# A change to a kernel

A Trainium2 kernel in Tile. Each change is traced through the code before it is run; then its result is given, and at the end why.

## The inputs

From the reference program:

~~~python
D_MODEL = 1024
BATCH = 1
SEQ = 512
DEPTH = 1
N_MIXERS = 2
NORM_EPS = 1e-6
ADA_STD = 0.5
MLA_HEADS = 8
Q_LORA = 256
KV_LORA = 256
QK_NOPE = 128
QK_ROPE = 64
V_HEAD = 128
ROPE_THETA = 10000.0
Q_BLOCK = 128
MLA_SCALE = (QK_NOPE + QK_ROPE) ** -0.5
MLA_IN_DIM = Q_LORA + KV_LORA + QK_ROPE
SSM_INNER = 2 * D_MODEL
SSM_HEAD_DIM = 64
SSM_HEADS = SSM_INNER // SSM_HEAD_DIM
SSM_GROUPS = 8
SSM_HPG = SSM_HEADS // SSM_GROUPS
SSM_STATE = 128
SSM_CONV = 4
SSM_CONV_DIM = SSM_INNER + 2 * SSM_GROUPS * SSM_STATE
SSM_IN_DIM = SSM_INNER + SSM_CONV_DIM + SSM_HEADS
SSM_CHUNK = 128
N_EXPERTS = 32
TOP_K = 4
EXPERT_FF = D_MODEL
SWIGLU_LIMIT = 7.0
SWIGLU_ALPHA = 1.702
MOE_BLOCK = 256
kernel_name = "hybrid_mla_ssd_moe_adaln"
~~~

The reference program's inputs, by name, type and shape:

~~~text
x: float32 [1, 512, 1024]
c: float32 [1, 1024]
positions: int32 [1, 512]
w_mod: float32 [1, 1024, 6144]
b_mod: float32 [1, 6144]
g_mix_norm: float32 [1, 1024]
g_ffn_norm: float32 [1, 1024]
mla_w_in: float32 [1, 1024, 576]
mla_g_q: float32 [1, 256]
mla_g_kv: float32 [1, 256]
mla_w_q_up: float32 [1, 256, 1536]
mla_w_kv_up: float32 [1, 256, 2048]
mla_w_out: float32 [1, 1024, 1024]
ssm_w_in: float32 [0, 1024, 6176]
ssm_conv_w: float32 [0, 4, 4096]
ssm_conv_b: float32 [0, 4096]
ssm_dt_bias: float32 [0, 32]
ssm_a_log: float32 [0, 32]
ssm_d: float32 [0, 32]
ssm_g_norm: float32 [0, 2048]
ssm_w_out: float32 [0, 2048, 1024]
moe_w_router: float32 [1, 1024, 32]
moe_b_router: float32 [1, 32]
moe_w_gate_up: float32 [1, 32, 1024, 2048]
moe_b_gate_up: float32 [1, 32, 2048]
moe_w_down: float32 [1, 32, 1024, 1024]
moe_b_down: float32 [1, 32, 1024]
g_final: float32 [1024]
~~~

## The kernel

This version passes the check below.

~~~python
import math
from contextlib import ExitStack
import numpy as np
import concourse.bass as bass
import concourse.tile as tile
from concourse import mybir
from concourse._compat import with_exitstack
FT = mybir.dt.float32
FR = mybir.dt.float32r
BF = mybir.dt.bfloat16
I32 = mybir.dt.int32
U32 = mybir.dt.uint32
AF = mybir.ActivationFunctionType
OP = mybir.AluOpType
PSUM = bass.MemoryType.PSUM
DRAM = bass.MemoryType.DRAM
S, D, H = 512, 1024, 8
NT, KD = S // 128, D // 128
E, K, F = 32, 4, 1024
EPS = 1e-6
SCALE = 192 ** -0.5
MAGIC = 12582912.0
NB = E + 16
NEXP = E
RING1, RING2, NH, NL, AHEAD = 6, 4, 4, 3, 3
C_ID, C_MASK, C_TRI, C_DUP, C_SELC, C_SELS, C_INVF = 0, 128, 256, 384, 512, 1024, 1536
NCONST = 1544
def constants():
    c = np.zeros((128, NCONST), np.float32)
    p = np.arange(128)
    c[:, C_ID:C_ID + 128] = np.eye(128)
    c[:, C_MASK:C_MASK + 128] = np.where(p[:, None] >= p[None, :], 0.0, -1e30)
    c[:, C_TRI:C_TRI + 128] = p[:, None] < p[None, :]
    c[:, C_DUP:C_DUP + 128] = p[:, None] % 64 == p[None, :] % 64
    for b in range(4):
        sel = p[:, None] == 32 * b + p[None, :] % 32
        c[:, C_SELC + 128 * b:C_SELC + 128 * (b + 1)] = sel
        c[:, C_SELS + 128 * b:C_SELS + 128 * (b + 1)] = np.where(p[None, :] % 64 < 32, -1.0, 1.0) * sel
    inv = np.float32(1.0) / (10000.0 ** (np.arange(0, 64, 2) / 64)).astype(np.float32)
    c[:, C_INVF] = inv[p % 32]
    return c
def pieces(v, quanta):
    out = []
    for q in quanta:
        h = math.floor(v / 2.0 ** q) * 2.0 ** q
        out.append(h)
        v -= h
    return out + [v]
@with_exitstack
def trunk(ctx, tc, a, out, dbg=None):
    nc = tc.nc
    V, A, PE, G, SY = nc.vector, nc.scalar, nc.tensor, nc.gpsimd, nc.sync
    dbg = dbg or {}
    pool = lambda st, name, bufs=1, **kw: st.enter_context(tc.tile_pool(name=name, bufs=bufs, **kw))
    const = pool(ctx, "const")
    ring = pool(ctx, "ring", RING1)
    dram = pool(ctx, "dram", space=DRAM)
    ctx.enter_context(tc.manual_schedule())
    def split(src, hi, lo):
        A.activation(hi, src, AF.Copy)
        V.tensor_tensor(lo, src, hi.bitcast(FT), OP.subtract)
    def mm3(ps, w, x, start, stop):
        PE.matmul(ps, w[0], x[0], start=start, stop=False)
        PE.matmul(ps, w[0], x[1], start=False, stop=False)
        PE.matmul(ps, w[1], x[0], start=False, stop=stop)
    def rsqrt(st, name, v):
        n = v.shape[1]
        y = st.tile([128, n], FT, name=name + "y")
        t = st.tile([128, n], FT, name=name + "t")
        V.tensor_scalar(y.bitcast(I32), v.bitcast(I32), 1, None, op0=OP.logical_shift_right)
        V.tensor_scalar(y.bitcast(I32), y.bitcast(I32), -1.0, float(0x5f3759df), op0=OP.mult, op1=OP.add)
        for i in range(4):
            V.tensor_tensor(t, y, y, OP.mult)
            V.scalar_tensor_tensor(t, t, -0.5, v, op0=OP.mult, op1=OP.mult)
            V.scalar_tensor_tensor(v if i == 3 else y, t, 1.5, y, op0=OP.add, op1=OP.mult)
    cst = const.tile([128, 512], FT, name="cst")
    ident = cst[:, C_ID:C_ID + 128]
    ones = const.tile([128, 1], FT, name="ones")
    identb = const.tile([128, 128], BF, name="identb")
    maskb = const.tile([128, 128], BF, name="maskb")
    cond = const.tile([128, KD], FT, name="cond")
    brow = const.tile([128, E], FT, name="brow")
    G.dma_start(brow, a["rows"][:, 6144:6176].to_broadcast([128, E]))
    x1d, h2d, gt2d = dram.tile([S, D], FT, name="x1d"), dram.tile([S, D], FT, name="h2d"), dram.tile([1, D], FT, name="gt2d")
    accd = dram.tile([S + 128, D], FT, name="accd")
    ph1 = ExitStack()
    ab = ExitStack()
    abp = pool(ab, "abp", side="right")
    p1 = pool(ph1, "p1")
    w1 = pool(ph1, "w1", 2)
    q1 = pool(ph1, "q1", 2, space=PSUM)
    q1l = pool(ph1, "q1l", space=PSUM)
    SY.dma_start(cst, a["consts"][:, :512])
    ct = p1.tile([128, KD], FT, name="ct")
    G.dma_start(ct, a["ct"])
    xt = p1.tile([128, NT, D], FT, name="xt")
    for t in range(NT):
        SY.dma_start(xt[:, t], a["x"][t * 128:(t + 1) * 128])
    sel = p1.tile([128, NCONST - 512], FT, name="sel")
    G.dma_start(sel, a["consts"][:, 512:])
    pos = p1.tile([128, 128], I32, name="pos")
    for b in range(4):
        G.dma_start(pos[32 * b:32 * b + 32], a["positions"][:, 128 * b:128 * (b + 1)].to_broadcast([32, 128]))
    small = p1.tile([128, 28], FT, name="small")
    G.dma_start(small, a["small"])
    bT, gmix, gq, gkv = small[:, 0:16], small[:, 16:24], small[:, 24:26], small[:, 26:28]
    V.memset(ones, 1.0)
    V.tensor_copy(identb, ident)
    V.tensor_copy(maskb, cst[:, C_MASK:C_MASK + 128])
    A.activation(cond, ct, AF.Silu)
    def mod_load(g, k):
        w = ring.tile([128, 2048], FT, name="ring")
        SY.dma_start(w, a["w_mod"][k * 128:(k + 1) * 128, g * 2048:(g + 1) * 2048])
        return w
    def mod_step(acc, w, k):
        if k == 0:
            V.tensor_scalar(acc, w, cond[:, 0:1], None, op0=OP.mult)
        else:
            V.scalar_tensor_tensor(acc, w, cond[:, k:k + 1], acc, op0=OP.mult, op1=OP.add)
    ss = p1.tile([128, NT], FT, name="ss")
    junk = p1.tile([128, D], FT, name="junk")
    acc = p1.tile([128, 2048], FT, name="acc0")
    w_in = []
    mw = [mod_load(0, k) for k in range(2)]
    for t in range(NT):
        A.activation(junk, xt[:, t], AF.Square, accum_out=ss[:, t:t + 1])
    V.tensor_scalar(ss, ss, 1.0 / D, EPS, op0=OP.mult, op1=OP.add)
    rsqrt(p1, "rx", ss)
    xnT = p1.tile([128, KD, S], FT, name="xnT")
    for t in range(NT):
        if t % 2 == 0:
            mod_step(acc, mw[t // 2], t // 2)
        xn = w1.tile([128, D], FT, name="xn")
        A.activation(xn, xt[:, t], AF.Copy, scale=ss[:, t:t + 1])
        for g in range(2):
            pt = q1.tile([128, 4, 128], FT, name="pt")
            for k in range(4):
                PE.transpose(pt[:, k], xn[:, (4 * g + k) * 128:(4 * g + k + 1) * 128], ident)
            A.activation(xnT[:, 4 * g:4 * g + 4, t * 128:(t + 1) * 128], pt, AF.Copy)
    for k in range(2, KD):
        w = mod_load(0, k)
        mod_step(acc, w, k)
    for g in range(3):
        w = ring.tile([128, 2048], FT, name="ring")
        n = 3 if g < 2 else 2
        SY.dma_start(w[:, :n * 640].rearrange("p (k c) -> p k c", k=n),
                     a["w_in"][g * 384:g * 384 + n * 128].rearrange("(k p) c -> p k c", p=128))
        w_in += [w[:, i * 640:(i + 1) * 640] for i in range(n)]
    pm = p1.tile([128, 16], FT, name="pm")
    for g in range(4):
        pt = q1.tile([128, 4, 128], FT, name="pt")
        for k in range(4):
            PE.transpose(pt[:, k], acc[:, (4 * g + k) * 128:(4 * g + k + 1) * 128], ident)
        V.tensor_reduce(pm[:, 4 * g:4 * g + 4], pt, axis=mybir.AxisListType.X, op=OP.add)
    m0 = p1.tile([128, 16], FT, name="m0")
    V.tensor_tensor(m0, pm, bT, OP.add)
    V.scalar_tensor_tensor(m0[:, 8:16], m0[:, 8:16], 1.0, gmix, op0=OP.add, op1=OP.mult)
    r = p1.tile([128, 128], FT, name="ang")
    n1 = p1.tile([128, 128], FT, name="n1")
    n2 = p1.tile([128, 128], FT, name="n2")
    big = 4096.0 * 2.0 * math.pi
    cs = pieces(big, (8, 1, -6, -13, -20))
    ds = pieces(2.0 * math.pi, (-9, -21))
    lim = 3.1415925
    rot = []
    step = lambda f, *x, **kw: rot.append(lambda: f(*x, **kw))
    ts = lambda o, i, c0, c1, **kw: step(V.tensor_scalar, o, i, c0, c1, **kw)
    sub = lambda o, n, c: step(V.scalar_tensor_tensor, o, n, -c, r, op0=OP.mult, op1=OP.add)
    step(V.tensor_copy, r, pos)
    ts(r, r, sel[:, C_INVF - 512:C_INVF - 511], None, op0=OP.mult)
    ts(n1, r, 1.0 / big, MAGIC, op0=OP.mult, op1=OP.add)
    ts(n1, n1, MAGIC, None, op0=OP.subtract)
    for c in cs[:3]:
        sub(r, n1, c)
    sub(n2, n1, big - sum(cs[:3]))
    ts(n2, n2, 0.5 / math.pi, MAGIC, op0=OP.mult, op1=OP.add)
    ts(n2, n2, MAGIC, None, op0=OP.subtract)
    for n, c in ((n2, ds[0]), (n1, cs[3]), (n1, cs[4]), (n2, ds[1]), (n1, cs[5]), (n2, ds[2])):
        sub(r, n, c)
    ts(r, r, lim, -lim, op0=OP.min, op1=OP.max)
    ts(n1, r, -1.0, None, op0=OP.mult)
    step(V.tensor_tensor, n1, n1, r, OP.max)
    ts(n1, n1, -1.0, math.pi / 2, op0=OP.mult, op1=OP.add)
    step(A.activation, n2, r, AF.Sin)
    step(A.activation, n1, n1, AF.Sin)
    pl = [q1l.tile([128, S], FT, name=f"lat{m}") for m in range(5)]
    for k in range(KD):
        wH = w1.tile([128, 640], FR, name="wH")
        wL = w1.tile([128, 640], FR, name="wL")
        split(w_in[k], wH, wL)
        hf = w1.tile([128, S], FT, name="hf")
        hH = w1.tile([128, S], FR, name="hH")
        hL = w1.tile([128, S], FR, name="hL")
        V.tensor_scalar(hf, xnT[:, k], m0[:, 8 + k:9 + k], m0[:, k:k + 1], op0=OP.mult, op1=OP.add)
        A.activation(hH, xnT[:, k], AF.Identity, scale=m0[:, 8 + k:9 + k], bias=m0[:, k:k + 1])
        V.tensor_tensor(hL, hf, hH.bitcast(FT), OP.subtract)
        for m in range(5):
            c = slice(m * 128, (m + 1) * 128)
            mm3(pl[m], (wH[:, c], wL[:, c]), (hH, hL), k == 0, k == KD - 1)
        for f in rot[:4]:
            f()
        del rot[:4]
    CC = abp.tile([128, S], FT, name="CC")
    SS = abp.tile([128, S], FT, name="SS")
    for src, c, dst in ((n1, C_SELC, CC), (n2, C_SELS, SS)):
        pt = q1.tile([128, 4, 128], FT, name="pt")
        for b in range(4):
            PE.matmul(pt[:, b], sel[:, c - 512 + b * 128:c - 512 + (b + 1) * 128], src, start=True, stop=True)
        A.activation(dst, pt.rearrange("p a b -> p (a b)"), AF.Copy)
    latH = abp.tile([128, 4, S], FR, name="latH")
    latL = abp.tile([128, 4, S], FR, name="latL")
    sq = [p1.tile([128, S], FT, name=f"sq{m}") for m in range(4)]
    for m in (2, 3, 0, 1):
        A.activation(sq[m], pl[m], AF.Square)
        if m < 2:
            A.activation(latH[:, m], pl[m], AF.Copy, scale=gq[:, m:m + 1])
        if m % 2:
            V.tensor_tensor(sq[m], sq[m - 1], sq[m], OP.add)
    rl = abp.tile([128, 8], FT, name="rl")
    for i in (1, 0):
        pt = q1.tile([128, 4, 128], FT, name="pt")
        for t in range(NT):
            PE.transpose(pt[:, t], sq[2 * i + 1][:, t * 128:(t + 1) * 128], ident)
        V.tensor_reduce(rl[:, 4 * i:4 * i + 4], pt, axis=mybir.AxisListType.X, op=OP.add)
        V.scalar_tensor_tensor(latL[:, i], pl[i], gq[:, i:i + 1], latH[:, i].bitcast(FT), op0=OP.mult, op1=OP.subtract)
    V.tensor_scalar(rl, rl, 1.0 / 256, EPS, op0=OP.mult, op1=OP.add)
    rsqrt(p1, "rl", rl)
    sq_scale = abp.tile([128, NT], FT, name="sq_scale")
    V.tensor_scalar(sq_scale, rl[:, 0:4], SCALE, None, op0=OP.mult)
    kr = p1.tile([128, S], FT, name="kr")
    V.tensor_tensor(kr[0:64], pl[4][0:64], CC[0:64], OP.mult)
    V.tensor_tensor(kr[64:128], pl[4][64:128], SS[64:128], OP.mult)
    pb = q1.tile([128, 4, 128], FT, name="pt")
    for t in range(NT):
        PE.matmul(pb[:, t], rl[:, 4 + t:5 + t].to_broadcast([128, 128]), ident, start=True, stop=True)
    rb = w1.tile([128, S], FT, name="rb")
    A.activation(rb, pb.rearrange("p a b -> p (a b)"), AF.Copy)
    for m in range(2, 4):
        ln = w1.tile([128, S], FT, name="ln")
        V.scalar_tensor_tensor(ln, pl[m], gkv[:, m - 2:m - 1], rb, op0=OP.mult, op1=OP.mult)
        split(ln, latH[:, m], latL[:, m])
    pk = q1.tile([128, 4, 128], FT, name="pt").rearrange("p a b -> p (a b)")
    PE.matmul(pk, cst[:, C_DUP:C_DUP + 128], kr, start=True, stop=True)
    krH = abp.tile([128, S], FR, name="krH")
    krL = abp.tile([128, S], FR, name="krL")
    split(pk, krH, krL)
    if "latH" in dbg:
        SY.dma_start(dbg["latH"], latH.bitcast(FT))
        SY.dma_start(dbg["latL"], latL.bitcast(FT))
        SY.dma_start(dbg["krH"], krH.bitcast(FT))
        SY.dma_start(dbg["krL"], krL.bitcast(FT))
        SY.dma_start(dbg["rl"], rl)
        SY.dma_start(dbg["CC"], CC)
        SY.dma_start(dbg["SS"], SS)
    ph1.close()
    hd = ExitStack()
    op_ = ExitStack()
    opool = pool(op_, "opool")
    p2 = pool(hd, "p2")
    w2 = pool(hd, "w2", 2)
    qS = pool(hd, "qS", 3, space=PSUM)
    qP = pool(hd, "qP", 2, space=PSUM)
    qT_ = pool(hd, "qT", 2, space=PSUM)
    qO = pool(hd, "qO", 1, space=PSUM)
    oH = opool.tile([128, H, S], FR, name="oH")
    oL = opool.tile([128, H, S], FR, name="oL")
    pT = [[p2.tile([128, 1408], FR, name=f"pT{i}{j}") for j in range(2)] for i in range(2)]
    for i in range(2):
        for j in range(2):
            V.memset(pT[i][j][:, 896:1024].bitcast(U32), 0)
    zero = oL[:, 6:8].rearrange("p a b -> p (a b)").bitcast(FT)
    V.memset(zero, 0.0)
    for t in range(NT + 1):
        G.dma_start(accd[t * 128:(t + 1) * 128], zero)
    PB_AT = (0, 128, 384, 768)
    PT_AT = (0, 512, 1152, 1024)
    NS = (256, 256, 384, 512)
    QN, QR, QW, KN, VV = 0, 256, 384, 512, 768
    up, vS, qrS, hs = {}, {}, {}, {}
    def load_up(p):
        raw = ring.tile([128, 2, 1024], FT, name="ring")
        SY.dma_start(raw, a["up"][p].rearrange("(k p) c -> p k c", p=128))
        wH = p2.tile([128, 2, 1024], FR, name="upH")
        wL = p2.tile([128, 2, 1024], FR, name="upL")
        for c in (slice(QR, KN), slice(QN, QR), slice(KN, VV), slice(VV, 1024)):
            split(raw[:, :, c], wH[:, :, c], wL[:, :, c])
        up[p] = (wH, wL)
    def project(ps, p, c, m):
        wH, wL = up[p]
        for k in range(2):
            mm3(ps, (wH[:, k, c:c + 128], wL[:, k, c:c + 128]), (latH[:, m + k], latL[:, m + k]), k == 0, k == 1)
    def rope_q(p):
        po = qP.tile([128, S], FT, name="prod")
        project(po, p, QR, 0)
        t1 = p2.tile([128, S], FT, name="t1")
        V.tensor_tensor(t1, po, CC, OP.mult)
        pw = qP.tile([128, S], FT, name="prod")
        project(pw, p, QW, 0)
        t2 = p2.tile([128, S], FT, name="t2")
        V.tensor_tensor(t2, pw, SS, OP.mult)
        V.tensor_tensor(t1, t1, t2, OP.add)
        qrS[p] = (p2.tile([128, S], FR, name="qrH"), p2.tile([128, S], FR, name="qrL"))
        split(t1, *qrS[p])
    def values(p):
        wH, wL = up[p]
        vS[p] = (p2.tile([128, NT, 256], FR, name="vH"), p2.tile([128, NT, 256], FR, name="vL"))
        for g in range(2):
            ps = qP.tile([128, 2, 256], FT, name="prod")
            for j in range(2):
                t = slice((2 * g + j) * 128, (2 * g + j + 1) * 128)
                for k in range(2):
                    mm3(ps[:, j], (latH[:, 2 + k, t], latL[:, 2 + k, t]), (wH[:, k, VV:], wL[:, k, VV:]), k == 0, k == 1)
            split(ps, vS[p][0][:, 2 * g:2 * g + 2], vS[p][1][:, 2 * g:2 * g + 2])
    def queries_keys(h):
        p, j = divmod(h, 2)
        qk = []
        for c, m, n in ((QN, 0, "q"), (KN, 2, "k")):
            ps = qP.tile([128, S], FT, name="prod")
            project(ps, p, c + 128 * j, m)
            x = (w2.tile([128, S], FR, name=n + "H"), w2.tile([128, S], FR, name=n + "L"))
            split(ps, *x)
            qk.append(x)
        hs[h] = qk
    PB, RS = {}, {}
    def scores(h):
        p, j = divmod(h, 2)
        (qH, qL), (kH, kL) = hs[h]
        r = slice(64 * j, 64 * j + 64)
        qrH, qrL = qrS[p]
        pb = w2.tile([128, 1280], FT, name="pb")
        mx = w2.tile([128, 3, NT], FT, name="mx")
        PB[h] = pb
        for i in range(NT):
            b = slice(i * 128, i * 128 + 128)
            n, m = NS[i], (i + 1) * 128
            ps = qS.tile([128, S], FT, name="s")
            mm3(ps[:, :n], (qH[:, b], qL[:, b]), (kH[:, :n], kL[:, :n]), True, False)
            mm3(ps[:, :n], (qrH[r, b], qrL[r, b]), (krH[r, :n], krL[r, :n]), False, False)
            PE.matmul(ps[:, b], identb, maskb, start=False, stop=True)
            V.tensor_reduce(mx[:, 0, i:i + 1], ps[:, :m], axis=mybir.AxisListType.X, op=OP.max)
            V.scalar_tensor_tensor(mx[:, 1, i:i + 1], mx[:, 0, i:i + 1], -1.0, sq_scale[:, i:i + 1], op0=OP.mult, op1=OP.mult)
            A.activation(pb[:, PB_AT[i]:PB_AT[i] + m], ps[:, :m], AF.Exp, bias=mx[:, 1, i:i + 1], scale=sq_scale[:, i:i + 1],
                         accum_out=mx[:, 2, i:i + 1])
        RS[h] = mx
    def normalise(h):
        mx, pb = RS[h], PB[h]
        V.reciprocal(mx[:, 2], mx[:, 2])
        for i in range(NT):
            m = (i + 1) * 128
            b = slice(PB_AT[i], PB_AT[i] + m)
            A.activation(pb[:, b], pb[:, b], AF.Copy, scale=mx[:, 2, i:i + 1])
    def turn(h):
        pb, (tH, tL) = PB[h], pT[h % 2]
        for g in ((0,), (1,), (3, 2)):
            ps = qT_.tile([128, S], FT, name="pt")
            n = 0
            for j in g:
                for i in range(j, NT):
                    PE.transpose(ps[:, n:n + 128], pb[:, PB_AT[i] + j * 128:PB_AT[i] + (j + 1) * 128], ident)
                    n += 128
            c = PT_AT[g[0]]
            split(ps[:, :n], tH[:, c:c + n], tL[:, c:c + n])
    def mix(h):
        p, j = divmod(h, 2)
        (vH, vL), (tH, tL) = vS[p], pT[h % 2]
        ps = qO.tile([128, S], FT, name="o")
        d = slice(128 * j, 128 * j + 128)
        for kb, q0, c in ((0, 0, 0), (1, 128, 512), (2, 256, 1152), (3, 256, 896)):
            n = S - q0
            mm3(ps[:, q0:], (vH[:, kb, d], vL[:, kb, d]), (tH[:, c:c + n], tL[:, c:c + n]), kb == 0, kb == 3)
        split(ps, oH[:, h], oL[:, h])
    macc = {}
    modr = {}
    def mod_parts():
        for g in (1, 2):
            macc[g] = abp.tile([128, 2048], FT, name="macc")
            for k in range(KD):
                w = mod_load(g, k)
                for n in range(2):
                    c = slice(n * D, (n + 1) * D)
                    mod_step(macc[g][:, c], w[:, c], k)
                    yield
            if g == 1:
                mod_row(0)
                mod_row(1)
                yield
    more = mod_parts()
    def fill(n):
        for _ in range(n):
            next(more, None)
    def mod_row(i):
        row = opool.tile([128, D], FT, name=f"modr{i}") if i < 3 else [p2.tile([128, 512], FT, name=n) for n in ("t1", "t2")]
        for n in range(2):
            c = slice(n * 512, (n + 1) * 512)
            r = row[:, c] if i < 3 else row[n]
            G.dma_start(r, a["rows"][:, i * D + n * 512:i * D + (n + 1) * 512].to_broadcast([128, 512]))
            ps = qP.tile([128, 512], FT, name="prod")
            PE.matmul(ps, ones.to_broadcast([128, 128]), macc[1 + i // 2][:, i % 2 * D + n * 512:i % 2 * D + (n + 1) * 512], start=True, stop=True)
            V.tensor_tensor(r, ps, r, OP.add)
            if i == 3:
                G.dma_start(gt2d[:, c], r[0:1])
        modr[i] = row
    load_up(0)
    rope_q(0)
    queries_keys(0)
    fill(1)
    scores(0)
    values(0)
    fill(1)
    for h in range(H):
        if h + 1 < H:
            if h % 2:
                load_up((h + 1) // 2)
                rope_q((h + 1) // 2)
                fill(1)
            normalise(h)
            queries_keys(h + 1)
            fill(1)
            turn(h)
            fill(1)
            scores(h + 1)
            fill(1)
            mix(h)
            fill(1)
            if h % 2:
                values((h + 1) // 2)
        else:
            normalise(h)
            turn(h)
            fill(99)
            mix(h)
            mod_row(2)
            mod_row(3)
    if "oH" in dbg:
        SY.dma_start(dbg["oH"], oH.bitcast(FT))
        SY.dma_start(dbg["oL"], oL.bitcast(FT))
    hd.close()
    ab.close()
    again = dict(reuse_waits="tile")
    r4s = ExitStack()
    r4 = pool(r4s, "r4", side="right", **again)
    p3s = ExitStack()
    p3 = pool(p3s, "p3", **again)
    w3 = pool(p3s, "w3", 2, **again)
    q3y = pool(p3s, "q3y", 2, space=PSUM, **again)
    q3t = pool(p3s, "q3t", 2, space=PSUM, **again)
    q3l = pool(p3s, "q3l", 1, space=PSUM, **again)
    tl = lambda name, *s, dt=FT: r4.tile([128, *s], dt, name=name)
    bc = lambda x, *s: x.to_broadcast([128, *s])
    AX = mybir.AxisListType.X
    NP = NT * K
    wr = p3.tile([128, KD, E], FT, name="wr")
    G.dma_start(wr, a["w_router"].rearrange("(k p) e -> p k e", p=128))
    g2 = p3.tile([128, D], FT, name="g2")
    G.dma_start(g2, a["rows"][:, 4096:5120].to_broadcast([128, D]))
    iota = tl("iota", 128)
    G.iota(iota, pattern=[[1, 128]], base=0, channel_multiplier=0, allow_small_or_imprecise_dtypes=True)
    tokid = tl("tokid", NT, K)
    G.iota(tokid, pattern=[[128, NT], [0, K]], base=-512, channel_multiplier=1, allow_small_or_imprecise_dtypes=True)
    pid = tl("pid", 1)
    G.iota(pid, pattern=[[0, 1]], base=512, channel_multiplier=1, allow_small_or_imprecise_dtypes=True)
    woH = p3.tile([128, KD, D], FR, name="woH")
    woL = p3.tile([128, KD, D], FR, name="woL")
    xr = {}
    def load_x(t):
        xr[t] = w3.tile([128, D], FT, name="xr")
        SY.dma_start(xr[t], a["x"][t * 128:(t + 1) * 128])
    for g in range(4):
        raw = ring.tile([128, 2, D], FT, name="ring")
        SY.dma_start(raw, a["w_out"][g * 256:(g + 1) * 256].rearrange("(k p) c -> p k c", p=128))
        for j in range(2):
            split(raw[:, j], woH[:, 2 * g + j], woL[:, 2 * g + j])
    load_x(0)
    load_x(1)
    tri = tl("tri", 128, dt=BF)
    V.tensor_copy(tri, cst[:, C_TRI:C_TRI + 128])
    oneb = tl("oneb", 128, dt=BF)
    V.memset(oneb, 1.0)
    ys, hx = {}, {}
    def out_proj(t):
        tok = slice(t * 128, (t + 1) * 128)
        y = q3y.tile([128, 2, 512], FT, name="y")
        for k in range(KD):
            for xx, ww in ((oH, woH), (oH, woL), (oL, woH)):
                for n in range(2):
                    PE.matmul(y[:, n], xx[:, k, tok], ww[:, k, n * 512:(n + 1) * 512], start=k == 0 and xx is oH and ww is woH,
                              stop=k == KD - 1 and xx is oL)
        ys[t] = y
    def residual(t):
        tok = slice(t * 128, (t + 1) * 128)
        x1 = w3.tile([128, D], FT, name="x1")
        V.tensor_tensor(x1, ys[t].rearrange("p a b -> p (a b)"), modr[0], OP.mult)
        V.tensor_tensor(x1, x1, xr[t], OP.add)
        G.dma_start(x1d[tok], x1)
        s2 = w3.tile([128, 1], FT, name="s2")
        A.activation(ys[t].rearrange("p a b -> p (a b)"), x1, AF.Square, accum_out=s2)
        V.tensor_scalar(s2, s2, 1.0 / D, EPS, op0=OP.mult, op1=OP.add)
        rsqrt(w3, "r2", s2)
        h = xr[t]
        V.scalar_tensor_tensor(h, x1, s2, modr[2], op0=OP.mult, op1=OP.mult)
        V.tensor_tensor(h, h, modr[1], OP.add)
        G.dma_start(h2d[tok], h)
        hx[t] = h
        if t + 2 < NT:
            load_x(t + 2)
    lgs = tl("lgs", NT, E)
    m8 = tl("m8", NT, 8)
    i8 = tl("i8", NT, 8, dt=U32)
    ex = tl("ex", NT, K)
    oh = tl("oh", NT, K, E)
    picked = tl("picked", NT, E, dt=BF)
    gate = tl("gate", NT, K)
    gs = tl("gs", NT, 2)
    sl = tl("sl", NT, K)
    val = tl("val", NT, K)
    pm = q3l.tile([128, 512], FT, name="misc")
    tab = q3l.tile([128, 2, E], FT, name="tab")
    def logits(t):
        hT = w3.tile([128, KD, 128], FT, name="hT", bufs=1)
        for g in range(2):
            pt = q3t.tile([128, 4, 128], FT, name="pt")
            for k in range(4):
                PE.transpose(pt[:, k], hx[t][:, (4 * g + k) * 128:(4 * g + k + 1) * 128], ident)
            A.activation(hT[:, 4 * g:4 * g + 4], pt, AF.Copy)
        pl = q3t.tile([128, 4, 128], FT, name="pt")
        for k in range(KD):
            PE.matmul(pl[:32, 0], wr[:, k], hT[:, k], start=k == 0, stop=k == KD - 1)
        lt = w3.tile([32, 128], FT, name="lt", bufs=1)
        A.activation(lt, pl[:32, 0], AF.Copy)
        PE.transpose(pm[:, 32 * t:32 * t + 32], lt, ident[:32, :32])
    def pos(t):
        return pm[:, 256 + 32 * t:288 + 32 * t]
    def choose(t):
        V.tensor_tensor(lgs[:, t], pm[:, 32 * t:32 * t + 32], brow, OP.add)
        V.max(m8[:, t], lgs[:, t])
        V.max_index(i8[:, t], m8[:, t], lgs[:, t])
        V.tensor_copy(ex[:, t], i8[:, t, :K])
        V.tensor_tensor(oh[:, t], bc(ex[:, t, :, None], K, E), bc(iota[:, None, :E], K, E), OP.is_equal)
        with nc.allow_low_precision("zeros and ones"):
            V.tensor_reduce(picked[:, t], oh[:, t].rearrange("p k e -> p e k"), axis=AX, op=OP.add)
        V.tensor_scalar(gs[:, t, 0:1], m8[:, t, 0:1], -1.0, None, op0=OP.mult)
        A.activation(gate[:, t], m8[:, t, :K], AF.Exp, bias=gs[:, t, 0:1], accum_out=gs[:, t, 1:2])
    def earlier(t):
        for u in range(t):
            PE.matmul(pos(t), oneb, picked[:, u], start=u == 0, stop=False)
        PE.matmul(pos(t), tri, picked[:, t], start=t == 0, stop=True)
    ohp = {}
    def place(t):
        V.reciprocal(gs[:, t, 1:2], gs[:, t, 1:2])
        V.tensor_scalar(gate[:, t], gate[:, t], gs[:, t, 1:2], None, op0=OP.mult)
        mine = r4.tile([128, K, E], FT, name="mine", bufs=2)
        V.tensor_tensor(mine, oh[:, t], bc(pos(t)[:, None, :], K, E), OP.mult)
        V.tensor_reduce(sl[:, t], mine, axis=AX, op=OP.add)
        ohs = r4.tile([128, K, 128], FT, name="ohs", bufs=2)
        V.tensor_tensor(ohs, bc(sl[:, t, :, None], K, 128), bc(iota[:, None, :], K, 128), OP.is_equal)
        V.tensor_tensor(val[:, t], tokid[:, t], sl[:, t], OP.subtract)
        ohc = r4.tile([128, 2, K, E], FT, name="ohc", bufs=2)
        for i, x in enumerate((val, gate)):
            V.tensor_tensor(ohc[:, i], oh[:, t], bc(x[:, t, :, None], K, E), OP.mult)
        ohp[t] = ohs, ohc
    def tabulate(t):
        ohs, ohc = ohp[t]
        for k in range(K):
            PE.matmul(tab, ohs[:, k], ohc[:, :, k], start=t == 0 and k == 0, stop=t == NT - 1 and k == K - 1)
    out_proj(0)
    V.scalar_tensor_tensor(modr[2], modr[2], 1.0, g2, op0=OP.add, op1=OP.mult)
    residual(0)
    out_proj(1)
    logits(0)
    residual(1)
    choose(0)
    out_proj(2)
    logits(1)
    earlier(0)
    residual(2)
    choose(1)
    place(0)
    out_proj(3)
    logits(2)
    earlier(1)
    tabulate(0)
    residual(3)
    choose(2)
    place(1)
    logits(3)
    earlier(2)
    tabulate(1)
    choose(3)
    earlier(3)
    place(2)
    place(3)
    tabulate(2)
    tabulate(3)
    gates = const.tile([128, NB], FT, name="gates")
    to = const.tile([128, NB], I32, name="to")
    fr = const.tile([128, NB], I32, name="fr")
    V.tensor_scalar(fr[:, :E], tab[:, 0], pid[:, 0:1], 511.0, op0=OP.add, op1=OP.min)
    V.tensor_scalar(to[:, :E], tab[:, 0], pid[:, 0:1], None, op0=OP.add)
    A.activation(gates[:, :E], tab[:, 1], AF.Copy)
    selx = const.tile([64, E + 16], FR, name="selx")
    V.tensor_copy(selx[0:32, :E], cst[0:32, :E])
    V.tensor_copy(selx[32:64, :E], cst[0:32, :E])
    p3s.close()
    op_.close()
    NX = NB - E
    xe = const.tile([128, NX + 1], I32, name="xe")
    late = []
    def rest_of_routing(new_psum):
        r6 = pool(r4s, "r6", side="right", **again)
        f32 = lambda n, *s: r6.tile([128, *s], FT, name=n)
        do = late.append
        op = lambda f, *x, **kw: do(lambda: f(*x, **kw))
        tt = lambda o, x, y, o_: op(V.tensor_tensor, o, x, y, o_)
        ts = lambda o, x, c0, c1, **kw: op(V.tensor_scalar, o, x, c0, c1, **kw)
        st = lambda o, x, c, y, o0, o1: op(V.scalar_tensor_tensor, o, x, c, y, op0=o0, op1=o1)
        flat = lambda x: x.rearrange("p t k -> p (t k)")
        cnt, ne, cu0, cu1, excl = (f32(n, E) for n in ("cnt", "ne", "cu0", "cu1", "excl"))
        jj, n0, eb, s2 = (f32(n, NP) for n in ("jj", "n0", "eb", "sl2"))
        def count():
            p = new_psum()
            for t in range(NT):
                PE.matmul(p[:, 0, :E], oneb, picked[:, t], start=t == 0, stop=t == NT - 1)
            V.tensor_copy(cnt, p[:, 0, :E])
        do(count)
        ts(ne, cnt, 128.0, None, op0=OP.is_gt)
        for m in (256.0, 384.0):
            st(ne, cnt, m, ne, OP.is_gt, OP.add)
        op(V.tensor_copy, cu0, ne)
        cu = (cu0, cu1)
        for i, d in enumerate((1, 2, 4, 8, 16)):
            s, o = cu[i % 2], cu[(i + 1) % 2]
            op(V.tensor_copy, o[:, :d], s[:, :d])
            tt(o[:, d:], s[:, d:], s[:, :E - d], OP.add)
        incl = cu1
        tt(excl, incl, ne, OP.subtract)
        for t in range(NT):
            mine = r4.tile([128, K, E], FT, name="mine", bufs=2)
            tt(mine, oh[:, t], bc(excl[:, None, :], K, E), OP.mult)
            op(V.tensor_reduce, eb[:, t * K:(t + 1) * K], mine, axis=AX, op=OP.add)
        s1 = flat(sl)
        ts(jj, s1, 127.5, None, op0=OP.is_gt)
        ts(n0, jj, 100.0, -101.0, op0=OP.mult, op1=OP.add)
        for m in (255.5, 383.5):
            st(jj, s1, m, jj, OP.is_gt, OP.add)
        tt(eb, eb, jj, OP.add)
        tt(eb, eb, n0, OP.add)
        st(s2, jj, -128.0, s1, OP.mult, OP.add)
        tt(flat(val), flat(tokid), s2, OP.subtract)
        ohx = f32("ohx", 3, NP, NX)
        tt(ohx[:, 2], bc(eb[:, :, None], NP, NX), bc(iota[:, None, :NX], NP, NX), OP.is_equal)
        for i, x in enumerate((val, gate)):
            tt(ohx[:, i], ohx[:, 2], bc(flat(x)[:, :, None], NP, NX), OP.mult)
        def table():
            p = new_psum()[:, 0, :2 * NX].rearrange("p (a x) -> p a x", a=2)
            for j in range(NP):
                if j % K == 0:
                    ohs = r4.tile([128, K, 128], FT, name="ohs", bufs=2)
                    V.tensor_tensor(ohs, bc(s2[:, j:j + K, None], K, 128), bc(iota[:, None, :], K, 128), OP.is_equal)
                PE.matmul(p, ohs[:, j % K], ohx[:, 0:2, j], start=j == 0, stop=j == NP - 1)
            V.tensor_scalar(fr[:, E:], p[:, 0], pid[:, 0:1], 511.0, op0=OP.add, op1=OP.min)
            V.tensor_scalar(to[:, E:], p[:, 0], pid[:, 0:1], None, op0=OP.add)
            V.tensor_copy(gates[:, E:], p[:, 1])
        do(table)
        x0, x1 = f32("x0", NX, E), f32("x1", NX, E)
        it = bc(iota[:, :NX, None], NX, E)
        tt(x0, bc(excl[:, None, :], NX, E), it, OP.is_le)
        tt(x1, bc(incl[:, None, :], NX, E), it, OP.is_gt)
        tt(x0, x0, x1, OP.mult)
        tt(x0, x0, bc(iota[:, None, :E], NX, E), OP.mult)
        xef = f32("xef", NX)
        op(V.tensor_reduce, xef, x0, axis=AX, op=OP.add)
        op(V.tensor_copy, xe[:, :NX], xef)
        op(V.tensor_copy, xe[:, NX:], incl[:, E - 1:])
        ts(selx[0:32, E:], xef[0:32], pid[0:32, 0:1], -512.0, op0=OP.subtract, op1=OP.is_equal)
        op(V.tensor_copy, selx[32:64, E:], selx[0:32, E:].bitcast(FT))
    mo = ExitStack()
    m4 = pool(mo, "m4", **again)
    ring2 = pool(mo, "ring2", RING2, **again)
    spl = pool(mo, "spl", **again)
    g4 = pool(mo, "g4", 2, **again)
    q5 = pool(mo, "q5", 1, space=PSUM, **again)
    qt5 = pool(mo, "qt5", 2, space=PSUM, **again)
    nring = [0]
    def chunk():
        i = nring[0] % (RING1 + RING2)
        nring[0] += 1
        return ring.tile([128, 2048], FT, name="ring") if i < RING1 else ring2.tile([128, 2048], FT, name="ring2")
    bt = m4.tile([64, 2 * F + D], FR, name="bt")
    for src, c0, n in ((a["b_gu"], 0, 2 * F), (a["b_dn"], 2 * F, D)):
        raw = chunk()
        SY.dma_start(raw[0:32, :n], src)
        A.activation(bt[0:32, c0:c0 + n], raw[0:32, :n], AF.Copy)
        V.tensor_tensor(bt[32:64, c0:c0 + n], raw[0:32, :n], bt[0:32, c0:c0 + n].bitcast(FT), OP.subtract)
    xT, aT = {}, {}
    rowtok = {}
    gx = [None, None]
    def gather(b):
        rowtok[b] = g4.tile([128, D], FT, name="xg") if b < E else gx[b % 2]
        G.indirect_dma_start(out=rowtok[b], out_offset=None, in_=h2d,
                             in_offset=bass.IndirectOffsetOnAxis(ap=fr[:, b:b + 1], axis=0))
    def turn_x(b):
        xT[b] = (m4.tile([128, KD, 128], FR, name="xH"), m4.tile([128, KD, 128], FR, name="xL"))
        for g in range(2):
            pt = qt5.tile([128, 4, 128], FT, name="pt")
            for k in range(4):
                PE.transpose(pt[:, k], rowtok[b][:, (4 * g + k) * 128:(4 * g + k + 1) * 128], ident)
            split(pt, xT[b][0][:, 4 * g:4 * g + 4], xT[b][1][:, 4 * g:4 * g + 4])
    def bias(ps, b, cols):
        for i, c in enumerate(cols):
            PE.matmul(ps[:, i], selx[:, b:b + 1].to_broadcast([64, 128]), bt[:, c:c + 512], start=True, stop=False)
    def load(kind, j, src):
        raw = chunk()
        if kind < 2:
            w = src("w_gu")[2 * j * 128:(2 * j + 2) * 128].rearrange("(k p) (s h c) -> p k s h c", k=2, s=2, h=2)
            for k in range(2):
                SY.dma_start(raw[:, k * 1024:(k + 1) * 1024].rearrange("p (s c) -> p s c", s=2), w[:, k, :, kind])
        else:
            r0 = (4 * (kind - 2) + 2 * j) * 128
            SY.dma_start(raw.rearrange("p (k c) -> p k c", k=2),
                         src("w_dn")[r0:r0 + 256].rearrange("(k p) c -> p k c", k=2))
        return raw
    def parts(raw):
        w = [spl.tile([128, 2048], FR, name=n, bufs=c) for n, c in (("wH", NH), ("wL", NL))]
        split(raw, *w)
        return [x.rearrange("p (k s c) -> p k s c", k=2, s=2) for x in w]
    def product(b, kind, j, w):
        n = (4, 4, 2, 2)[kind]
        if j == 0 and kind < 3:
            ps_of[b, kind] = q5.tile([128, 2, 512], FT, name=("ga", "gb", "dn")[kind])
            bias(ps_of[b, kind], b, (512 * kind if kind < 2 else 2 * F, F + 512 * kind if kind < 2 else 2 * F + 512))
        ps = ps_of[b, min(kind, 2)]
        for k in range(2):
            kk = 2 * j + k
            x = xT[b] if kind < 2 else aT[b, kind - 2]
            end = j == n - 1 and k == 1 and kind != 2
            for xx, ww, last in ((x[0], w[0], False), (x[0], w[1], False), (x[1], w[0], end)):
                for i in range(2):
                    PE.matmul(ps[:, i], xx[:, kk], ww[:, k, i], start=False, stop=last)
    ps_of, gl, pts = {}, {}, {}
    def act1(b, half):
        ps = ps_of[b, half]
        g = m4.tile([128, 512], FT, name="g")
        u = m4.tile([128, 512], FT, name="u")
        V.tensor_scalar(g, ps[:, 0], 7.0, None, op0=OP.min)
        A.activation(g, g, AF.Silu, scale=1.702)
        V.tensor_scalar(u, ps[:, 1], 7.0, -7.0, op0=OP.min, op1=OP.max)
        gl[b, half] = g, u
    def act2(b, half):
        g, u = gl[b, half]
        V.scalar_tensor_tensor(g, u, 1.0, g, op0=OP.add, op1=OP.mult)
    def act3(b, half):
        g, u = gl[b, half]
        pt = qt5.tile([128, 4, 128], FT, name="pt")
        for k in range(4):
            PE.transpose(pt[:, k], g[:, k * 128:(k + 1) * 128], ident)
        pts[b, half] = pt
    def act4(b, half):
        pt = pts[b, half]
        h, l = m4.tile([128, 4, 128], FR, name=f"aH{half}"), m4.tile([128, 4, 128], FR, name=f"aL{half}")
        A.activation(h, pt, AF.Copy, scale=1.0 / 1.702)
        V.scalar_tensor_tensor(l, pt, 1.0 / 1.702, h.bitcast(FT), op0=OP.mult, op1=OP.subtract)
        aT[b, half] = (h, l)
    def put(b):
        y = g4.tile([128, D], FT, name="y")
        A.activation(y, ps_of[b, 2].rearrange("p a b -> p (a b)"), AF.Copy, scale=gates[:, b:b + 1])
        G.indirect_dma_start(out=accd, out_offset=bass.IndirectOffsetOnAxis(ap=to[:, b:b + 1], axis=0),
                             in_=y, in_offset=None, compute_op=OP.add)
    def run(slots, src, after, ahead=AHEAD):
        ws = {}
        def prepare(i):
            if i < len(slots):
                b, kind, j = slots[i]
                ws[i] = parts(load(kind, j, src(b)))
        for i in range(ahead):
            prepare(i)
        for i, (b, kind, j) in enumerate(slots):
            product(b, kind, j, ws.pop(i))
            todo = after(b, kind, j)
            for f in todo[0]:
                f()
            prepare(i + ahead)
            for f in todo[1]:
                f()
            if late and i > 3:
                for f in late[:3]:
                    f()
                del late[:3]
    def after(b, kind, j):
        first, then = [], []
        at = (kind, j)
        if at == (0, 0) and b and b < NEXP:
            then += [lambda: act3(b - 1, 1), lambda: act4(b - 1, 1)]
        if at == (0, 3):
            first += [lambda: act1(b, 0)]
            then += [lambda: act2(b, 0)]
        if at == (1, 0):
            if b:
                first += [lambda: put(b - 1)]
            then += [lambda: act3(b, 0), lambda: act4(b, 0)]
        if at == (0, 1) and b + 1 < NEXP:
            then += [lambda: gather(b + 1)]
        if at == (1, 3):
            first += [lambda: act1(b, 1)]
            if b + 1 < NEXP:
                first += [lambda: turn_x(b + 1)]
            then += [lambda: act2(b, 1)]
        if at == (2, 1) and b == NEXP - 1:
            then += [lambda: act3(b, 1), lambda: act4(b, 1)]
        return first, then
    gather(0)
    rest_of_routing(lambda: qt5.tile([128, 4, 128], FT, name="pt"))
    turn_x(0)
    slots = []
    for b in range(NEXP):
        slots += [(b, 0, j) for j in range(4)]
        if b:
            slots += [(b - 1, 3, j) for j in range(2)]
        slots += [(b, 1, j) for j in range(4)] + [(b, 2, j) for j in range(2)]
    slots += [(NEXP - 1, 3, j) for j in range(2)]
    run(slots, lambda b: lambda n: a[n][b], after)
    put(NEXP - 1)
    for f in late:
        f()
    r4s.close()
    gx[:] = [g4.tile([128, D], FT, name="xg") for _ in range(2)]
    gather(E)
    nx = nc.values_load(xe[0:1, NX:NX + 1], min_val=0, max_val=NX)
    def extra(j):
        b = E + j
        r = nc.values_load(xe[0:1, j:j + 1], engines=[mybir.EngineType.SP], min_val=0, max_val=E - 1)
        e = lambda n: a[n][bass.ds(r, 1)].rearrange("o k c -> (o k) c")
        turn_x(b)
        if j + 2 < NX:
            gather(b + 1)
        def after(b, kind, j):
            first, then = [], []
            if (kind, j) == (0, 3):
                first, then = [lambda: act1(b, 0)], [lambda: act2(b, 0)]
            if (kind, j) == (1, 0):
                then = [lambda: act3(b, 0), lambda: act4(b, 0)]
            if (kind, j) == (1, 3):
                first, then = [lambda: act1(b, 1)], [lambda: act2(b, 1)]
            if (kind, j) == (2, 1):
                then = [lambda: act3(b, 1), lambda: act4(b, 1)]
            return first, then
        run([(b, 0, j) for j in range(4)] + [(b, 1, j) for j in range(4)] + [(b, 2, j) for j in range(2)]
            + [(b, 3, j) for j in range(2)], lambda b: e, after)
        put(b)
    conds = ExitStack()
    for j in range(NX - 1):
        conds.enter_context(tc.If(nx > j))
        extra(j)
    conds.close()
    mo.close()
    fs = ExitStack()
    f1 = pool(fs, "f1", 1)
    f2 = pool(fs, "f2", NT)
    gt = f1.tile([128, D], FT, name="gt")
    SY.dma_start(gt, gt2d.to_broadcast([128, D]))
    gf = f1.tile([128, D], FT, name="gf")
    SY.dma_start(gf, a["rows"][:, 5120:6144].to_broadcast([128, D]))
    sf = f1.tile([128, NT], FT, name="sf")
    xs = []
    for t in range(NT):
        tok = slice(t * 128, (t + 1) * 128)
        xx = f2.tile([128, D], FT, name="xx")
        yy = f2.tile([128, D], FT, name="yy")
        xs.append(xx)
        SY.dma_start(yy, accd[tok])
        SY.dma_start(xx, x1d[tok])
        V.tensor_tensor(yy, yy, gt, OP.mult)
        V.tensor_tensor(xx, xx, yy, OP.add)
        A.activation(yy, xx, AF.Square, accum_out=sf[:, t:t + 1])
    V.tensor_scalar(sf, sf, 1.0 / D, EPS, op0=OP.mult, op1=OP.add)
    rsqrt(f1, "rf", sf)
    for t in range(NT):
        V.scalar_tensor_tensor(xs[t], xs[t], sf[:, t:t + 1], gf, op0=OP.mult, op1=OP.mult)
        SY.dma_start(out[t * 128:(t + 1) * 128], xs[t])
    fs.close()
def layout(i):
    f = lambda n: np.asarray(i[n])
    cols = lambda v: v.reshape(-1, 128).T
    w_in = f("mla_w_in")[0]
    q = f("mla_w_q_up")[0].reshape(256, 4, 2, 192)
    kv = f("mla_w_kv_up")[0].reshape(256, 4, 2, 256)
    flat = lambda v: v.reshape(256, 4, -1)
    up = np.concatenate([
        flat(q[..., :128]), flat(q[..., 128:]),
        flat(np.concatenate([q[..., 160:], q[..., 128:160]], -1)),
        flat(kv[..., :128]), flat(kv[..., 128:])], -1)
    small = np.concatenate([cols(f("b_mod")[0, :2048]), cols(f("g_mix_norm")[0]), cols(f("mla_g_q")[0]),
                            cols(f("mla_g_kv")[0])], 1)
    return {
        "x": f("x")[0], "ct": cols(f("c")[0]), "positions": f("positions"), "w_mod": f("w_mod")[0],
        "small": small, "consts": constants(),
        "w_in": np.concatenate([w_in, w_in[:, 544:], w_in[:, 512:544]], 1),
        "up": up.transpose(1, 0, 2), "w_out": f("mla_w_out")[0],
        "rows": np.concatenate([f("b_mod")[0, 2048:], f("g_ffn_norm")[0], f("g_final"), f("moe_b_router")[0]])[None],
        "w_router": f("moe_w_router")[0], "w_gu": f("moe_w_gate_up")[0], "w_dn": f("moe_w_down")[0],
        "b_gu": f("moe_b_gate_up")[0], "b_dn": f("moe_b_down")[0],
    }
def kernel(**inputs):
    import concourse.bacc as bacc
    from concourse.bass_utils import run_bass_kernel_spmd
    nc = bacc.Bacc("TRN2", target_bir_lowering=False, num_devices=1)
    arrays, aps = {}, {}
    for name, v in layout(inputs).items():
        v = np.ascontiguousarray(v)
        arrays[f"in_{name}"] = v
        aps[name] = nc.dram_tensor(f"in_{name}", v.shape, mybir.dt.from_np(v.dtype), kind="ExternalInput").ap()
    out = nc.dram_tensor("out_0", (S, D), FT, kind="ExternalOutput").ap()
    with tile.TileContext(nc) as tc:
        trunk(tc, aps, out)
    r = run_bass_kernel_spmd(nc, [arrays], core_ids=[0])
    return r.results[0]["out_0"].reshape(1, S, D)
~~~

## The check

Each version is built for the chip and then run in the instruction-level simulator with its race detector on. The run must end, and the outputs must be finite and agree with the reference within bounds. A version can fail by a data race, a semaphore race, a deadlock, NaN or inf, wrong values, a read of memory that it has not written, or a refusal by the build. The simulator fills memory that was never written with NaN and refuses most reads of bytes that still belong to an earlier tile. Tile gives a tile its slot at its first write; tiles of one tag take their slots in the order in which the code first writes them, while other ready work may be reordered; a deadlock over slots is found when the kernel is built.

## Change 1, to the kernel above

~~~diff
--- before.py
+++ after.py
@@ -183,6 +183,21 @@
     ts(n1, n1, -1.0, math.pi / 2, op0=OP.mult, op1=OP.add)
     step(A.activation, n2, r, AF.Sin)
     step(A.activation, n1, n1, AF.Sin)
+    macc = {}
+    modr = {}
+    def mod_parts():
+        for g in (1, 2):
+            macc[g] = abp.tile([128, 2048], FT, name="macc")
+            for k in range(KD):
+                w = mod_load(g, k)
+                for n in range(2):
+                    c = slice(n * D, (n + 1) * D)
+                    mod_step(macc[g][:, c], w[:, c], k)
+                    yield
+    more = mod_parts()
+    def fill(n):
+        for _ in range(n):
+            next(more, None)
     pl = [q1l.tile([128, S], FT, name=f"lat{m}") for m in range(5)]
     for k in range(KD):
         wH = w1.tile([128, 640], FR, name="wH")
@@ -200,6 +215,7 @@
         for f in rot[:4]:
             f()
         del rot[:4]
+        fill(1)
     CC = abp.tile([128, S], FT, name="CC")
     SS = abp.tile([128, S], FT, name="SS")
     for src, c, dst in ((n1, C_SELC, CC), (n2, C_SELS, SS)):
@@ -369,25 +385,6 @@
             n = S - q0
             mm3(ps[:, q0:], (vH[:, kb, d], vL[:, kb, d]), (tH[:, c:c + n], tL[:, c:c + n]), kb == 0, kb == 3)
         split(ps, oH[:, h], oL[:, h])
-    macc = {}
-    modr = {}
-    def mod_parts():
-        for g in (1, 2):
-            macc[g] = abp.tile([128, 2048], FT, name="macc")
-            for k in range(KD):
-                w = mod_load(g, k)
-                for n in range(2):
-                    c = slice(n * D, (n + 1) * D)
-                    mod_step(macc[g][:, c], w[:, c], k)
-                    yield
-            if g == 1:
-                mod_row(0)
-                mod_row(1)
-                yield
-    more = mod_parts()
-    def fill(n):
-        for _ in range(n):
-            next(more, None)
     def mod_row(i):
         row = opool.tile([128, D], FT, name=f"modr{i}") if i < 3 else [p2.tile([128, 512], FT, name=n) for n in ("t1", "t2")]
         for n in range(2):
@@ -406,22 +403,23 @@
     fill(1)
     scores(0)
     values(0)
-    fill(1)
     for h in range(H):
         if h + 1 < H:
-            if h % 2:
-                load_up((h + 1) // 2)
-                rope_q((h + 1) // 2)
-                fill(1)
             normalise(h)
             queries_keys(h + 1)
-            fill(1)
+            if h % 2 == 0 and h + 2 < H:
+                load_up(h // 2 + 1)
             turn(h)
             fill(1)
             scores(h + 1)
             fill(1)
+            if h % 2 == 0 and h + 2 < H:
+                rope_q(h // 2 + 1)
             mix(h)
             fill(1)
+            if h == 3:
+                mod_row(0)
+                mod_row(1)
             if h % 2:
                 values((h + 1) // 2)
         else:
~~~

### Trace

1. The diff, hunk by hunk.
 - Hunk 1 defines `macc`, `modr`, `mod_parts`, `more` and `fill` before the latent loop. The generator loses its `if g == 1:` block, which called `mod_row(0)`, `mod_row(1)` and yielded. It touches pool `abp` tag `macc` (bufs 1) and tag `ring`.
 - Hunk 2 adds `fill(1)` to each of the KD = 8 trips of the latent loop.
 - Hunk 3 removes the old definitions.
 - Hunk 4 drops the `fill(1)` after `values(0)` and the one after `queries_keys(h + 1)`. It moves `load_up` to just after `queries_keys` at even h and `rope_q` to between `scores(h + 1)` and `mix(h)`. It calls `mod_row(0)` and `mod_row(1)` at `h == 3`. It takes tiles of tags `ring`, `upH`, `upL`, `qrH`, `qrL`, `t1`, `t2`, `prod`, `modr0`, `modr1`.

2. Names. The generator uses `abp`, `KD`, `D`, `mod_load` and `mod_step`, all defined above the new place. `abp` opened before `p1` and closes at `ab.close()`, after the heads. `mod_row` reads `macc` and `modr` from the same function scope, and its first call comes after its definition. The first `mod_step` for each half has k = 0 and writes `acc` without reading it, so no unwritten bytes are read there.

3. Space in phase 1. `macc` takes 2048 * 4 = 8 KiB of `abp` while p1 and w1 are live, as it did before the change. Roughly: ring 48, w1 2 * 19 = 38, p1 about 60, const about 4, abp about 32 with macc. That is about 182 KiB against about 208 usable, a margin far above 5 KiB.

4. Ring slots during the latent loop. Eight mod tiles were followed by three `w_in` tiles, and all eight mod tiles are used before the loop. The loop adds four loads, at trips k = 0, 2, 4, 6. Three slots are free of `w_in`. The fourth load, at k = 6, takes the slot of the first added load, whose last read is its second `mod_step` at k = 1, earlier on Vector. No cycle arises.

5. `load_up` earlier: does it overwrite weights still needed? `upH` has one slot. At h = 0, `up[0]` is read by `values(0)` before the loop and by `queries_keys(1)` just above the `load_up(1)` call. Later, `queries_keys(2)` reads `up[1]`. At h = 1, `values(1)` reads `up[1]`. At h = 2, `queries_keys(3)` reads `up[1]` and then `load_up(2)` runs. At h = 4, `load_up(3)` follows `queries_keys(5)`. At h = 6, `h + 2 < H` is false. Every old reader precedes its successor's first write.

6. `rope_q` earlier: `qrS[0]` is last read in `scores(1)`, printed before `rope_q(1)` at h = 0. `scores(2)` reads `qrS[1]` in trip 1. `rope_q(2)` at h = 2 follows `scores(3)`, and `rope_q(3)` at h = 4 follows `scores(5)`. `rope_q` reads `up[p]`, already loaded in the same trip. `mix(h)` reads `vS[p]`: `mix(1)` reads `vS[0]`, then `values(1)` writes the new pair. Those orders are consistent.

7. Now the accumulators, counting `next(more)`. Each g has KD * 2 = 16 yields. Calls 1 to 16 belong to g = 1, and call 17 enters g = 2.
 - Latent loop: calls 1 to 8.
 - The `fill(1)` between `queries_keys(0)` and `scores(0)`: call 9.
 - Trip h = 0 has three fills: 10, 11, 12.
 - Trip h = 1: 13, 14, 15.
 - Trip h = 2: 16 after `turn(2)`, 17 after `scores(3)`, 18 after `mix(2)`.
 - Trip h = 3: 19, 20, 21, then `mod_row(0)` and `mod_row(1)`.

8. Is `macc[1]` complete at `mod_row(0)`? Yes, since call 16. Is its storage still its own? `macc[g] = abp.tile([128, 2048], FT, name="macc")` uses one name for both g, and `abp = pool(ab, "abp", side="right")` takes the default `bufs=1`. So `macc[1]` and `macc[2]` share one slot. The dictionary holds two tile objects but not two buffers.

9. Follow call 17. It makes `macc[2]`, issues `mod_load(2, 0)`, then `V.tensor_scalar(acc, w, cond[:, 0:1], None, op0=OP.mult)` as the first write of `macc[2]`. That write needs the slot, hence the release of `macc[1]`, which depends on every accessor of `macc[1]`. The accessors include the matmuls of `mod_row(0)` and `mod_row(1)`, whose operand is `macc[1 + i // 2]` with i // 2 = 0. Those are in trip 3, after call 17 in the code.

10. Can those matmuls run first? They follow, in the PE stream, `queries_keys(4)`, `turn(3)`, `scores(4)` and `mix(3)`. Those need Vector results issued behind the blocked write: for example `split` in `queries_keys(4)` writes `qL` and `kL` with `V.tensor_tensor`, which `scores(4)` reads. The kernel enters `tc.manual_schedule()`, so streams keep the written order. The Trainium skill describes VectorE's queue as strict FIFO and matmuls as starting and completing in program order. The cycle is: Vector write of `macc[2]` → release of `macc[1]` → `mod_row` matmul → earlier PE work → Vector work behind the blocked write. Later tiles cannot break it.

11. Could it instead appear as stale data? That would need the slot given away before the later reads were counted. Since the release covers all accessors, the allocation waits for a release that never comes. The removed `if g == 1:` block called `mod_row(0)` and `mod_row(1)` inside the generator, before `macc[2]` existed; this placed the readers ahead of the successor's first write. The new `if h == 3:` calls come five fills too late (17 to 21).

12. Remaining places. At h = 7, `fill(99)` finishes g = 2 before `mod_row(2)` and `mod_row(3)`, with no further successor. The `t1`/`t2` tiles taken by `mod_row(3)` follow the last `rope_q(3)`. The `prod` bank pair rotates with readers that follow each writer directly. Nothing else is found.

13. Weighing. The reordering of `load_up` and `rope_q` holds. The single-slot `macc` tag does not: its second tile is first written at call 17 in trip 2, while its first tile is still to be read in trip 3. This holds on every schedule that keeps the written order, and it is met while slots are allocated. The forecast is a deadlock over the `macc` slot, found by the build; the less likely alternative is a refused read of a replaced tile.

Verdict before the run: it deadlocks (chance of passing: 3 in 100).

### Result

The version deadlocked.

~~~text
DeadlockException: Deadlock detected!
Tile ring_1626 (needed by I-1627, InstDMACopy from kernel.py::113) is waiting for a slot of tag 'ring' (without tag= or offset=, a tile's tag is its name) of pool 'ring' (bufs=6); all of that tag's slots are held by ring_1162, ring_1250, ring_1315, ring_1395, ring_1473, ring_1561.
Tile macc_1161 (needed by I-1164, InstTensorScalarPtr from kernel.py::117) is waiting for a slot of tag 'macc' (without tag= or offset=, a tile's tag is its name) of pool 'abp' (bufs=1); all of that tag's slots are held by macc_288.
Tile prod_1209 (needed by I-1210, InstMatmult from kernel.py::63) is waiting for a slot of tag 'prod' (without tag= or offset=, a tile's tag is its name) of pool 'qP' (bufs=2); all of that tag's slots are held by prod_1165, prod_1174.
If the tiles on a line above must be live at the same time, raise bufs= for their tag or give some of them another tag.
  line 910, in kernel: with tile.TileContext(nc) as tc:
~~~

## Trying a fix

Step 9 of the trace found this fault: I-1164 is the first write of `macc_1161`, that is `macc[2]`, and `macc_288` is `macc[1]`, still owed to both `mod_row` calls. The `prod` and `ring` lines are work queued behind it. The repair puts those readers before `macc[2]` is written.

~~~diff
--- before.py
+++ after.py
@@ -195,4 +195,8 @@
                     mod_step(macc[g][:, c], w[:, c], k)
                     yield
+            if g == 1:
+                mod_row(0)
+                mod_row(1)
+                yield
     more = mod_parts()
     def fill(n):
@@ -418,7 +422,4 @@
             mix(h)
             fill(1)
-            if h == 3:
-                mod_row(0)
-                mod_row(1)
             if h % 2:
                 values((h + 1) // 2)
~~~

Call 17, after `scores(3)` at h = 2, now issues both rows, and call 18 writes `macc[2]`, so every reader of `macc[1]` comes first. `mod_row` is defined and `qP` and `opool` are open by then. The `prod` tiles it takes follow those of `queries_keys(3)`, whose splits are already issued. No storage is added, and `fill(99)` still finishes g = 2. The remaining risk is a fault that the deadlock hid in the moved loads. Chance of passing: 92 in 100.

The patched version passed the check.

The run confirms that the reordered readers clear the deadlock and that the moved loads hide no second fault that the check finds; the patched version was not run on a chip. The patch cures the fault for the check. It gives up the row products in trip h = 3 and moves each step of g = 2 one call later. Direct calls to both `mod_row`s after `scores(3)` in trip h = 2, before its `fill(1)`, would also serve.

## Why change 1 failed

The deciding rule, that a slot is freed only after all its tile's accessors, comes from the message's slot lines and from how Tile makes releases. Before the change, the `if g == 1:` block inside the generator protected these lines: both `mod_row` calls read `macc[1]` before the generator could make `macc[2]`.

On a chip. The build stops while the instructions are being ordered, so no program exists and nothing reaches a chip.

The trace in hindsight. The forecast was right. Steps 7 to 10 decided it, and their count of calls holds when recounted. Step 1 omits that the `fill(1)` after the old `rope_q` also went, though step 7 counts without it. Step 10 gives the `split` in `queries_keys(4)` as an example; the message shows the Tensor queue likely stopping sooner, at a `prod` slot behind `rope_q(2)`. Step 10 also rests on reading `tc.manual_schedule()` as keeping written order, whose code is not printed. The result settles the doubt in step 13 between a build deadlock and a refused read, and the pass of the patched version bears out the finding that the moves of `load_up` and `rope_q` hold.

To carry over. When a change moves the reads of a tile, or the first write of a later tile that must take its slot, check that every access of the old tile can finish without waiting for that first write or for work queued behind it. Issuing all those accesses first is the simple way. Where a generator makes the new tile, count its steps to find where that write falls.
